# A change to a kernel

A Trainium2 kernel in Tile. Each change is traced through the code before it is run; then its result is given, and at the end why.

## The inputs

From the reference program:

~~~python
D_MODEL = 4096
BATCH = 1
SEQ = 256
DEPTH = 1
A_KDIM = 128
A_VDIM = 128
A_WIDTH = D_MODEL // 2
A_HEADS = A_WIDTH // A_VDIM
A_KWIDTH = A_HEADS * A_KDIM
CHUNK = 64
B_HEAD_DIM = 128
B_WIDTH = D_MODEL // 2
B_HEADS = B_WIDTH // (2 * B_HEAD_DIM)
B_QK_WIDTH = B_HEADS * 2 * B_HEAD_DIM
Q_BLOCK = 128
NORM_EPS = 1e-6
SUBLN_EPS = 1e-5
NEG_INF = -1e30
kernel_name = "hgrn2_diffattn_gated_hybrid"
_drawn_inputs = setup_inputs
def setup_inputs(seed: int = 0) -> dict:
    key = jax.random.key(seed)
    ks = jax.random.split(key, 16)
    n_in = 2 * A_KWIDTH + 2 * A_WIDTH + 2 * B_QK_WIDTH + 2 * B_WIDTH + 2 * D_MODEL
    f32 = jnp.float32
    return {
        "x": jax.random.normal(ks[0], (BATCH, SEQ, D_MODEL), f32),
        "norm_w": 1.0 + 0.02 * jax.random.normal(ks[1], (DEPTH, D_MODEL), f32),
        "w_in": jax.random.normal(ks[2], (DEPTH, D_MODEL, n_in), f32) * D_MODEL ** -0.5,
        "lower_bound_table": 1.0 + 0.1 * jax.random.normal(ks[3], (DEPTH + 1, A_KWIDTH), f32),
        "hgrn_norm_w": 1.0 + 0.02 * jax.random.normal(ks[4], (DEPTH, A_VDIM), f32),
        "lambda_q1": 0.1 * jax.random.normal(ks[5], (DEPTH, B_HEAD_DIM), f32),
        "lambda_k1": 0.1 * jax.random.normal(ks[6], (DEPTH, B_HEAD_DIM), f32),
        "lambda_q2": 0.1 * jax.random.normal(ks[7], (DEPTH, B_HEAD_DIM), f32),
        "lambda_k2": 0.1 * jax.random.normal(ks[8], (DEPTH, B_HEAD_DIM), f32),
        "subln_w": 1.0 + 0.02 * jax.random.normal(ks[9], (DEPTH, 2 * B_HEAD_DIM), f32),
        "w_branch_a": jax.random.normal(ks[10], (DEPTH, A_WIDTH, D_MODEL), f32) * A_WIDTH ** -0.5,
        "w_branch_b": jax.random.normal(ks[11], (DEPTH, B_WIDTH, D_MODEL), f32) * B_WIDTH ** -0.5,
        "w_out": jax.random.normal(ks[12], (DEPTH, D_MODEL, D_MODEL), f32) * D_MODEL ** -0.5,
        "final_w": 1.0 + 0.02 * jax.random.normal(ks[13], (D_MODEL,), f32),
    }
def setup_inputs(seed=0):
    import zlib
    import numpy as np
    out = dict(_drawn_inputs(seed))
    spreads = {}
    factors = {'norm_w': 3.172,
     'hgrn_norm_w': 8.0,
     'lambda_q1': 2.817,
     'lambda_k2': 8.0,
     'subln_w': 8.0,
     'final_w': 2.882}
    for name, (base, spread) in spreads.items():
        noise = np.random.default_rng([zlib.crc32(name.encode()), seed]).standard_normal(out[name].shape)
        drawn = base * np.exp(spread * noise) if base else spread * noise
        out[name] = __import__('jax').numpy.asarray(drawn.astype(out[name].dtype))
    for name, factor in factors.items():
        out[name] = (out[name] * factor).astype(out[name].dtype)
    return out
~~~

## The kernel

This version passes the check below. Parts that the changes do not touch are left out, as marked.

~~~python
from collections import deque
from contextlib import ExitStack
import concourse.bass as bass
import concourse.tile as tile
from concourse import mybir
from concourse.masks import make_identity
from concourse._compat import with_exitstack
F32 = mybir.dt.float32
F32R = mybir.dt.float32r
AF = mybir.ActivationFunctionType
ALU = mybir.AluOpType
AX = mybir.AxisListType
PSUM = bass.MemoryType.PSUM
DRAM = bass.MemoryType.DRAM
P = 128
D = 4096
S = 256
KT = D // P
CHUNK = 64
NCH = S // CHUNK
# ... lines 21 to 25 left out
NORM_EPS = 1e-6
SUBLN_EPS = 1e-5
NEG = -1e30
LAM_INIT = 0.2
SCALE = 128 ** -0.5
PIECE = 2048
LOAD_AHEAD = 3
# ... lines 33 to 39 stand in the diff
    nc = tc.nc
    act, dve, pool, pe = nc.scalar, nc.vector, nc.gpsimd, nc.tensor
    const = ctx.enter_context(tc.tile_pool(name="const", bufs=1))
    uy = ctx.enter_context(tc.tile_pool(name="uy", bufs=8))
# ... lines 44 to 52 stand in the diff
    warm = const.tile([P, 1], F32, name="warm")
    dve.memset(warm, 0.0)
    act.activation(warm, warm, AF.Copy)
    idle = const.tile([P, 512], mybir.dt.bfloat16, name="idle")
    dve.memset(idle, 0.0)
    ps_idle = acc.tile([P, 512], F32, name="ps_idle", tag="acc")
    for _ in range(10):
        pe.matmul(ps_idle, idle[:, :P], idle, start=True, stop=True)
    nw_sb = const.tile([P, KT], F32, name="nw_sb")
    pool.dma_start(nw_sb, nw)
    ident = const.tile([P, P], F32, name="ident")
    make_identity(nc, ident)
    ones = const.tile([P, P], F32, name="ones")
    pool.memset(ones, 1.0)
    eps_a = const.tile([P, 1], F32, name="eps_a")
    pool.memset(eps_a, NORM_EPS)
    eps_b = const.tile([P, 1], F32, name="eps_b")
    pool.memset(eps_b, SUBLN_EPS)
# ... lines 71 to 81 stand in the diff
                t = wraw.tile([P, PIECE], F32, name="w", tag="w")
                self.raw[i] = t
                self.loaded += 1
                if i > 1:
                    m = HALF if i < HEAD else PIECE
                    for c in range(0, PIECE, m):
# ... lines 88 to 118 stand in the diff
        q.dma_start(t[:, k : k + n], xT[:, 4 * c + k : 4 * c + k + n, :])
    def split_u(c, t, ut, ks=range(4)):
        for k in ks:
            kt = 4 * c + k
            act.activation(ut[:, k, 0, :], t[:, k, :], AF.Copy, scale=nw_sb[:, kt : kt + 1])
            dve.scalar_tensor_tensor(
                ut[:, k, 1, :], t[:, k, :], nw_sb[:, kt : kt + 1], f32(ut[:, k, 0, :]),
                op0=ALU.mult, op1=ALU.subtract,
            )
    rstd = const.tile([P, 2], F32, name="rstd")
    rstd_bc = const.tile([P, S], F32, name="rstd_bc")
    ssq_x = const.tile([P, 2, 4], F32, name="ssq_x")
    def x_square(i, t):
        r, c = i // 4, i % 4
        nc.sync.dma_start(t, x[r * P : (r + 1) * P, c * 1024 : (c + 1) * 1024])
        act.activation(t, t, AF.Square, accum_out=ssq_x[:, r, c : c + 1])
    def x_rstd():
        ms = const.tile([P, 2], F32, name="ms")
        dve.tensor_reduce(ms, ssq_x, axis=AX.X, op=ALU.add)
        act.activation(ms, ms, AF.Sqrt, scale=1.0 / D, bias=eps_a)
        dve.reciprocal(rstd, ms)
        for t in range(2):
            dve.tensor_scalar(rstd_bc[:, t * P : (t + 1) * P], ident, rstd[:, t : t + 1], None, op0=ALU.mult)
    def x_rstd_bc():
        ps = mx.tile([P, 512], F32, name="ps_r", tag="mx")
        pe.matmul(ps[:, :S], ones, rstd_bc, start=True, stop=True)
        act.activation(rstd_bc, ps[:, :S], AF.Copy)
    todo = deque()
    def step():
        if todo:
            f = todo.popleft()
            if f is not None:
                f()
    def mm_stat(ps, wh, wl, ut, k, first, last):
        pe.matmul(ps, wh, ut[:, k].rearrange("p a s -> p (a s)"), start=first, stop=False)
        pe.matmul(ps[:, :S], wl, ut[:, k, 0, :], start=False, stop=last)
    def sum_halves(ps, dst=None):
        t = gp.tile([P, S], F32, name="half", tag="gt")
        act.activation(t, ps[:, S:], AF.Copy)
        dst = t if dst is None else dst
        dve.tensor_tensor(dst, ps[:, :S], t, op=ALU.add)
        return dst
    def scaled(ps, dst):
# ... lines 162 to 177 stand in the diff
    def stat_unit(m, done):
        st = {}
        def fn(n, hi, lo):
            if n == 0:
                st["ps"] = acc.tile([P, 512], F32, name="ps_s", tag="acc")
            for k in range(8):
                kt = 8 * n + k
                mm_stat(st["ps"], hi[:, k * P : (k + 1) * P], lo[:, k * P : (k + 1) * P],
                        u[kt // 4], kt % 4, kt == 0, kt == KT - 1)
            if n == 3:
                done(st["ps"])
        add([w_stat[m, 0], w_stat[m, 1]], fn)
    def kout_unit(b, done, pre=None):
        st = {}
        def fn(n, hi, lo):
            if n == 0:
                st["ps"] = [acc.tile([P, 512], F32, name=f"ps_k{j}", tag="acc") for j in range(4)]
            if pre:
                pre(n)
            for j in range(4):
                for k in range(2):
                    o = k * 512 + j * P
                    kt = 2 * n + k
                    mm_stat(st["ps"][j], hi[:, o : o + P], lo[:, o : o + P], u[kt // 4], kt % 4, kt == 0, kt == KT - 1)
            if n == 15:
                for j in range(4):
                    done(j, st["ps"][j])
        add([w_mov[b, n] for n in range(8)], fn)
    def mov_mm(ps, ut, k, wh, wl, first, last, ts=(0, 1)):
        for t in ts:
            uh = ut[:, k, 0, t * P : (t + 1) * P]
            ul = ut[:, k, 1, t * P : (t + 1) * P]
            pe.matmul(ps[t], uh, wh, start=first, stop=False)
            pe.matmul(ps[t], uh, wl, start=False, stop=False)
            pe.matmul(ps[t], ul, wh, start=False, stop=last)
    def mov_unit(srcs, src_tiles, done, start=None):
        st = {}
        def fn(n, hi, lo):
            if n == 0:
                st["ps"] = [acc.tile([P, 512], F32, name=f"ps_m{t}", tag="acc") for t in range(2)]
                if start:
                    start(st)
            for k in range(2):
                kt = 2 * n + k
                mov_mm(st["ps"], src_tiles[kt // 4], kt % 4, hi[:, k * 512 : (k + 1) * 512],
                       lo[:, k * 512 : (k + 1) * 512], kt == 0, kt == KT - 1)
# ... lines 224 to 261 stand in the diff
    slw_sb = const.tile([P, 2], F32, name="slw_sb")
    nlam = const.tile([P, 1], F32, name="nlam")
    cmask = const.tile([P, S], F32, name="cmask")
    o_dram = [dram.tile([P, 4, S], F32, name=f"o_dram{g}") for g in range(8)]
    g_dram = [[dram.tile([P, 512], F32, name=f"g_dram{b}_{t}") for t in range(2)] for b in range(16)]
    def tables():
        t2 = const.tile([P, 2, A_HEADS], F32, name="t2")
# ... lines 269 to 275 left out
        for r in range(2):
            dve.tensor_tensor(t2[:, r, :], t2[:, r, :], mxt, op=ALU.subtract)
        act.activation(t2, t2, AF.Exp)
        dve.tensor_tensor(mxt, t2[:, 0, :], t2[:, 1, :], op=ALU.add)
        dve.reciprocal(mxt, mxt)
        dve.tensor_tensor(lb, t2[:, 0, :], mxt, op=ALU.mult)
        dve.tensor_scalar(oml, lb, -1.0, 1.0, op0=ALU.mult, op1=ALU.add)
        pr = const.tile([P, 2], F32, name="pr")
        dve.tensor_tensor(pr, lv[:, 0:2], lv[:, 2:4], op=ALU.mult)
        ps = mx.tile([P, 512], F32, name="ps_l", tag="mx")
        pe.matmul(ps[:, 0:2], ones, pr, start=True, stop=True)
        act.activation(pr, ps[:, 0:2], AF.Exp)
        dve.tensor_tensor(nlam, pr[:, 1:2], pr[:, 0:1], op=ALU.subtract)
        dve.tensor_scalar(nlam, nlam, LAM_INIT, None, op0=ALU.subtract)
        dve.tensor_scalar(slw_sb, slw_sb, 1.0 - LAM_INIT, None, op0=ALU.mult)
        pool.memset(cmask, 1.0)
        pool.memset(cmask.rearrange("p (c s) -> p c s", s=CHUNK)[:, :, 0:1], 0.0)
    with tc.tile_pool(name="tmp", bufs=1) as tmp:
        dist = tmp.tile([P, S], F32, name="dist")
        def big(tag):
            return tmp.tile([P, 4, S], F32, name=tag, tag=tag)
# ... lines 297 to 300 left out
        def rows(t):
            return fl(t).rearrange("p (t c) -> p t c", t=2)
        def finish(T, seg, eps, scale, slot):
            n = 1024 // seg
            o, sq, g = T["o"], T["sq"], T["g"]
            def stats():
                ss = tmp.tile([P, n], F32, name="ss", tag="ss", bufs=2)
                dve.tensor_reduce(ss, fl(sq).rearrange("p (n c) -> p n c", c=seg), axis=AX.X, op=ALU.add)
                act.activation(ss, ss, AF.Sqrt, scale=1.0 / seg, bias=eps)
                dve.reciprocal(ss, ss)
                T["ss"] = ss
            def gate():
                sg = big("sg")
                act.activation(fl(sg), fl(g), AF.Sigmoid)
                pool.tensor_tensor(fl(sg), fl(sg), fl(g), op=ALU.mult)
                T["silu"] = sg
            def apply():
                o3 = fl(o).rearrange("p (n c) -> p n c", c=seg)
                dve.tensor_tensor(o3, o3, T["ss"].unsqueeze(2).to_broadcast([P, n, seg]), op=ALU.mult)
                dve.tensor_tensor(fl(o), fl(o), fl(T["silu"]), op=ALU.mult)
            def turn():
                oT = big("oT")
                for tb in range(2):
                    ps = mx.tile([P, 4, P], F32, name="ps_t", tag="mx")
                    for j in range(4):
                        pe.transpose(ps[:, j], rows(o)[:, tb, j * P : (j + 1) * P], ident)
                    c = slice(tb * P, (tb + 1) * P)
                    if len(scale) == 1:
                        act.activation(oT[:, :, c], ps, AF.Copy, scale=scale[0])
                    else:
                        for i in range(2):
                            act.activation(oT[:, i::2, c], ps[:, i::2], AF.Copy, scale=scale[i])
                pool.dma_start(o_dram[slot], oT)
            return [gate, stats, apply, turn]
        def rows_done(T, k, then):
            def d(st):
                t = T[k] = big(k)
                for i in range(2):
                    act.activation(rows(t)[:, i], st["ps"][i], AF.Copy, scale=rstd[:, i : i + 1])
                todo.extend(then)
            return d
        def hgrn_group(g):
# ... lines 343 to 345 left out
            heads = slice(g * HPG, (g + 1) * HPG)
            def chunks(t):
                return t.rearrange("p h (c s) -> p h c s", s=CHUNK)
            def s1a():
                z, sg = T["z"], big("sg")
                act.activation(fl(sg), fl(z), AF.Sigmoid)
                act.activation(fl(z), fl(z), AF.Sigmoid, scale=-1.0)
# ... lines 353 to 397 left out
            def pv(tb):
                def f():
# ... lines 400 to 408 left out
                    pf = ps.rearrange("p h c -> p (h c)")
# ... lines 410 to 434 left out
            if g == 0:
# ... lines 436 to 442 left out
                for k in range(2):
                    load_x(1, xt[1], 2 * k, 2)
                    stream.load_part(1, 1024 * k, 1024)
                load_x(2, xt[2])
                split_u(0, xt.pop(0), u[0])
            for j in range(HPG):
                stat_unit(g * HPG + j, q_done(j))
            mov_unit([w_mov[12 + g, n] for n in range(8)], u, rows_done(T, "g", []))
            mov_unit([w_mov[4 + g, n] for n in range(8)], u, rows_done(T, "v", [pv(0), pv(1), end]))
        def attn_group(g):
            T = {}
            T["q"], T["k"] = big("q"), big("z")
            def soft(hh):
                def f():
                    H = g * BHPG + hh
                    q, k = T["q"], T["k"]
                    bias = tmp.tile([P, S], F32, name="bias", tag="bias")
                    slope = 2.0 ** (-8.0 * (H + 1.0) / B_HEADS)
                    dve.tensor_scalar(bias, dist, -slope, None, op0=ALU.mult)
                    pool.affine_select(bias[:, P:S], bias[:, P:S], pattern=[[-1, P]], base=0,
                                       channel_multiplier=1, compare_op=ALU.is_ge, fill=NEG)
                    e0 = tmp.tile([P, 2, P], F32, name="e0", tag=f"e0{hh}")
                    e1 = tmp.tile([P, 2, S], F32, name="e1", tag=f"e1{hh}")
                    for qb, e in ((0, e0), (1, e1)):
                        n = P * (qb + 1)
                        ps = mx.tile([P, 512], F32, name="ps_s2", tag="mx")
# ... lines 469 to 472 left out
                        bb = bias[:, S - n : S]
                        for i in range(2):
                            dve.scalar_tensor_tensor(e[:, i], p3[:, i], SCALE, bb, op0=ALU.mult, op1=ALU.add)
                        nm = tmp.tile([P, 2], F32, name="nm", tag="nm", bufs=4)
                        sm = tmp.tile([P, 2], F32, name="sm", tag="sm", bufs=4)
                        dve.tensor_reduce(nm, e, axis=AX.X, op=ALU.max, negate=True)
                        for i in range(2):
                            act.activation(e[:, i], e[:, i], AF.Exp, bias=nm[:, i : i + 1], accum_out=sm[:, i : i + 1])
                        dve.reciprocal(sm, sm)
                        dve.tensor_tensor(sm[:, 1:2], sm[:, 1:2], nlam, op=ALU.mult)
                        dve.tensor_scalar(e[:, 1], e[:, 1], sm[:, 1:2], None, op0=ALU.mult)
                        dve.scalar_tensor_tensor(e[:, 0], e[:, 0], sm[:, 0:1], e[:, 1], op0=ALU.mult, op1=ALU.add)
                    T["e", hh] = (e0, e1)
                return f
            def transp(hh):
                def f():
                    e0, e1 = T["e", hh]
                    ps = mx.tile([P, 512], F32, name="ps_at", tag="mx")
                    pe.transpose(ps[:, 0:P], e0[:, 0, :], ident)
                    pe.transpose(ps[:, P:S], e1[:, 0, 0:P], ident)
                    pe.transpose(ps[:, S : S + P], e1[:, 0, P:S], ident)
                    aT = tmp.tile([P, 3 * P], F32, name="aT", tag=f"aT{hh}")
                    act.activation(aT, ps[:, : 3 * P], AF.Copy)
                    T["aT", hh] = aT
                return f
            def pv(hh):
                def f():
                    if hh == 0:
                        T["o"], T["sq"] = big("o"), big("sq")
                    aT, v = T["aT", hh], rows(T["v"])
                    c = slice(hh * 256, (hh + 1) * 256)
                    ps = mx.tile([P, 2, 256], F32, name="ps_pv", tag="mx")
                    pe.matmul(ps[:, 0], aT[:, 0:P], v[:, 0, c], start=True, stop=True)
                    pe.matmul(ps[:, 1], aT[:, P:S], v[:, 0, c], start=True, stop=False)
                    pe.matmul(ps[:, 1], aT[:, S : S + P], v[:, 1, c], start=False, stop=True)
                    act.activation(rows(T["o"])[:, :, c], ps, AF.Copy)
                    act.activation(rows(T["sq"])[:, :, c], ps, AF.Square)
                return f
            def end():
                todo.extend(finish(T, 256, eps_b, [slw_sb[:, 0:1], slw_sb[:, 1:2]], 4 + g))
            def q_done(j):
                return lambda ps: scaled(ps, T["q"][:, j])
            def k_done(j):
                def d(ps):
                    scaled(ps, T["k"][:, j])
                    if j == 3:
                        todo.extend([soft(0), soft(1), transp(0), transp(1)])
# ... lines 520 to 524 left out
            mov_unit([w_mov[16 + g, n] for n in range(8)], u, rows_done(T, "g", []))
            mov_unit([w_mov[8 + g, n] for n in range(8)], u, rows_done(T, "v", [pv(0), pv(1), end]))
        pool.iota(dist, pattern=[[-1, S]], base=P, channel_multiplier=1, allow_small_or_imprecise_dtypes=True)
        XTAG = ("o", "sq", "g", "oT")
        xt = {c: big(XTAG[c]) for c in range(3)}
        todo.extend([None, None, tables, None])
        todo.extend([lambda i=i: x_square(i, big(XTAG[i % 2])) for i in range(8)])
        todo.extend([x_rstd, x_rstd_bc])
        for g in range(A_GROUPS):
            hgrn_group(g)
            run()
# ... lines 536 to 666 stand in the diff
    return w.reshape(k // 2048, 16, P, n // P, P).transpose(3, 0, 2, 1, 4).reshape(n // P, k // 2048, P, PIECE)
def _mov(w):
    k, n = w.shape
    return w.reshape(k // 512, 4, P, n // 512, 512).transpose(3, 0, 2, 1, 4).reshape(n // 512, k // 512, P, PIECE)
def _wide(w):
    k, n = w.shape
    w = w.reshape(k // 256, 2, P, n // 1024, 2, 512).transpose(3, 0, 2, 1, 4, 5).reshape(n // 1024, k // 256, P, 4, 512)
    return w[:, :, :, [1, 0, 2, 3]].reshape(n // 1024, k // 256, P, PIECE)
def kernel(x, norm_w, w_in, lower_bound_table, hgrn_norm_w, lambda_q1, lambda_k1,
           lambda_q2, lambda_k2, subln_w, w_branch_a, w_branch_b, w_out, final_w):
# ... lines 677 to 679 left out
    a = {n: np.asarray(v) for n, v in dict(
        x=x, norm_w=norm_w, w_in=w_in, lbt=lower_bound_table, hnw=hgrn_norm_w, lq1=lambda_q1, lk1=lambda_k1,
        lq2=lambda_q2, lk2=lambda_k2, slw=subln_w, wa=w_branch_a, wb=w_branch_b, wo=w_out, fw=final_w).items()}
    w = a["w_in"][0]
    c = [0, 2048, 4096, 6144, 8192, 10240, 12288, 14336, 16384, 20480, 24576]
    aq, af, ai, ag, bq, bk, bv, bg, ga, gb = (w[:, c[i] : c[i + 1]] for i in range(10))
    ins = {
        "xT": a["x"][0].T.reshape(KT, P, S).transpose(1, 0, 2),
        "x": a["x"][0],
        "nw": a["norm_w"][0].reshape(KT, P).T,
        "w_stat": np.concatenate([_stat(t) for t in (aq, bq, bk)]),
# ... lines 691 to 697 stand in the diff
        "slw": a["slw"].reshape(2, P).T,
        "fw": a["fw"],
    }
    ins = {n: np.ascontiguousarray(v) for n, v in ins.items()}
    nc = bacc.Bacc("TRN2", target_bir_lowering=False, num_devices=1)
    aps = [nc.dram_tensor(f"in_{n}", v.shape, mybir.dt.from_np(v.dtype), kind="ExternalInput").ap() for n, v in ins.items()]
    o = nc.dram_tensor("out_0", _OUT, F32, kind="ExternalOutput").ap()
    with tile.TileContext(nc) as tc:
        trunk_kernel(tc, *aps, o)
    r = run_bass_kernel_spmd(nc, [{f"in_{n}": v for n, v in ins.items()}], core_ids=[0])
    return r.results[0]["out_0"].reshape(1, S, D)
~~~

## The check

Each version is built for the chip and then run in the instruction-level simulator with its race detector on. The run must end, and the outputs must be finite and agree with the reference within bounds. A version can fail by a data race, a semaphore race, a deadlock, NaN or inf, wrong values, a read of memory that it has not written, or a refusal by the build. The simulator fills memory that was never written with NaN and refuses most reads of bytes that still belong to an earlier tile. Tile gives a tile its slot at its first write; tiles of one tag take their slots in the order in which the code first writes them, while other ready work may be reordered; a deadlock over slots is found when the kernel is built.

## Change 1, to the kernel above

~~~diff
--- before.py
+++ after.py
@@ -33,7 +33,6 @@
 HALF = PIECE // 2
 SPLIT_AHEAD = 3
 HEAD = 4
-KEEP = 10
 AHEAD = 100
 @with_exitstack
 def trunk_kernel(ctx, tc, xT, x, nw, w_stat, w_mov, w_gate, w_branch, w_out, lbt, hnw, lamv, slw, fw, out):
@@ -44,9 +43,10 @@
     wraw = ctx.enter_context(tc.tile_pool(name="wraw", bufs=3))
     whi = ctx.enter_context(tc.tile_pool(name="whi", bufs=4))
     wlo = ctx.enter_context(tc.tile_pool(name="wlo", bufs=4))
-    gp = ctx.enter_context(tc.tile_pool(name="gp", bufs=4))
-    acc = ctx.enter_context(tc.tile_pool(name="acc", bufs=4, space=PSUM))
-    mx = ctx.enter_context(tc.tile_pool(name="mx", bufs=4, space=PSUM))
+    gp = ctx.enter_context(tc.tile_pool(name="gp", bufs=6))
+    early = ctx.enter_context(ExitStack())
+    acc = early.enter_context(tc.tile_pool(name="acc", bufs=4, space=PSUM))
+    mx = early.enter_context(tc.tile_pool(name="mx", bufs=4, space=PSUM))
     dram = ctx.enter_context(tc.tile_pool(name="dram", bufs=1, space=DRAM))
     def f32(ap):
         return ap.bitcast(F32)
@@ -71,11 +71,22 @@
     class Stream:
         def __init__(self):
             self.src = []
+            self.kind = []
+            self.chunks = []
+            self.first = []
             self.raw = {}
             self.split = {}
-            self.keep = {}
             self.loaded = 0
             self.done = 0
+            self.ring = [(whi, wlo)]
+            self.at = 0
+            self.ahead = SPLIT_AHEAD
+        def append(self, src, kind):
+            i = len(self.src)
+            self.src.append(src)
+            self.kind.append(kind)
+            self.first.append(len(self.chunks))
+            self.chunks.extend((i, c) for c in range(4 if kind == "S" else 2))
         def load_to(self, n):
             while self.loaded < min(n, len(self.src)):
                 i = self.loaded
@@ -88,31 +99,45 @@
                         self.load_part(i, c, m)
         def load_part(self, i, c, n):
             nc.sync.dma_start(self.raw[i][:, c : c + n], self.src[i][:, c : c + n])
+        def tiles(self):
+            a, b = self.ring[self.at % len(self.ring)]
+            self.at += 1
+            hi = a.tile([P, HALF], F32R, name="hi", tag="hi")
+            lo = b.tile([P, HALF], F32R, name="lo", tag="lo")
+            return hi, lo
+        def sums(self, i):
+            w = self.raw[i]
+            t = self.raw[i, "T"] = self.tp.tile([P, 1536], F32, name="wt", tag="wt")
+            dve.tensor_tensor(w[:, 0:512], w[:, 0:512], w[:, 512:1024], op=ALU.add)
+            dve.tensor_tensor(t[:, 0:512], w[:, 0:512], w[:, 1536:2048], op=ALU.subtract)
+            dve.tensor_tensor(
+                t[:, 512:1536].rearrange("p (a c) -> p a c", a=2), w[:, 512:1536].rearrange("p (a c) -> p a c", a=2),
+                t[:, 0:512].unsqueeze(1).to_broadcast([P, 2, 512]), op=ALU.subtract,
+            )
         def split_to(self, n):
-            while self.done < min(n, 2 * len(self.src)):
-                i = self.done
-                self.load_to(i // 2 + 1)
-                t = self.raw[i // 2]
-                if i % 2:
-                    del self.raw[i // 2]
-                t = t[:, (i % 2) * HALF : (i % 2 + 1) * HALF]
-                if i in self.keep:
-                    hi, lo = self.keep.pop(i)
-                else:
-                    hi = whi.tile([P, HALF], F32R, name="hi", tag="hi")
-                    lo = wlo.tile([P, HALF], F32R, name="lo", tag="lo")
-                m = HALF // 2 if i < HEAD else HALF
+            while self.done < min(n, len(self.chunks)):
+                i, c = self.chunks[self.done]
+                self.load_to(i + 1)
+                hi, lo = self.tiles()
                 with tc.high_priority(AHEAD):
-                    for c in range(0, HALF, m):
-                        act.activation(hi[:, c : c + m], t[:, c : c + m], AF.Copy)
-                        dve.tensor_tensor(lo[:, c : c + m], t[:, c : c + m], f32(hi[:, c : c + m]), op=ALU.subtract)
-                self.split[i] = (hi, lo)
+                    if self.kind[i] == "S" and c == 0:
+                        self.sums(i)
+                    t = self.raw[i] if c < 2 else self.raw[i, "T"]
+                    o = (c % 2) * HALF
+                    w = HALF if c < 3 else 512
+                    m = HALF // 2 if i < HEAD // 2 else w
+                    for k in range(0, w, m):
+                        act.activation(hi[:, k : k + m], t[:, o + k : o + k + m], AF.Copy)
+                        dve.tensor_tensor(lo[:, k : k + m], t[:, o + k : o + k + m], f32(hi[:, k : k + m]), op=ALU.subtract)
+                if c == (3 if self.kind[i] == "S" else 1):
+                    del self.raw[i]
+                    self.raw.pop((i, "T"), None)
+                self.split[self.done] = (hi, lo)
                 self.done += 1
         def take(self, i):
-            self.split_to(2 * i + SPLIT_AHEAD)
-            yield self.split.pop(2 * i)
-            self.split_to(2 * i + 1 + SPLIT_AHEAD)
-            yield self.split.pop(2 * i + 1)
+            for n in range(self.first[i], self.first[i] + (4 if self.kind[i] == "S" else 2)):
+                self.split_to(n + self.ahead)
+                yield self.split.pop(n)
     stream = Stream()
     u = [uy.tile([P, 4, 2, S], F32R, name="u", tag="uy") for _ in range(8)]
     def load_x(c, t, k=0, n=4, q=nc.sync):
@@ -162,16 +187,18 @@
         t = sum_halves(ps)
         dve.tensor_tensor(dst, t, rstd_bc, op=ALU.mult)
     plan = []
-    def add(srcs, fn):
+    def add(srcs, fn, kinds=None, post=None):
         for n, s in enumerate(srcs):
-            stream.src.append(s)
-            plan.append((n, fn))
+            stream.append(s, kinds[n] if kinds else "P")
+            plan.append((n, fn, kinds, post))
     def run():
         for i in range(run.at, len(plan)):
-            n, fn = plan[i]
+            n, fn, kinds, post = plan[i]
             stream.load_to(i + LOAD_AHEAD)
             for r, (hi, lo) in enumerate(stream.take(i)):
-                fn(2 * n + r, hi, lo)
+                fn((n, r) if kinds else 2 * n + r, hi, lo)
+            if post:
+                post(n)
             step()
         run.at = len(plan)
     run.at = 0
@@ -224,38 +251,123 @@
             if n == 15:
                 done(st)
         add(srcs, fn)
-    def wide_unit(srcs, src_tiles, done):
-        st = {}
-        last = 2 * len(srcs) - 1
-        def cols(r, n):
-            c = n if r % 2 else 1 - n
-            return slice(c * 512, (c + 1) * 512)
+    ORDER = (("P1", "p5"), (0, 1), ("P6", "P7"), (2,))
+    def block(t, n):
+        return 2 * t + n
+    def wide_unit(srcs, kinds, pf, sf, bank, final, post=None, tail=1, kt0=0):
+        last = len(srcs) - 1
+        left = {}
+        for kind in kinds:
+            for b in (("P1", "p5", "P6", "P7", 0, 1, 2) if kind == "S" else (0, 0, 1, 1, 2, 2, 3, 3)):
+                left[b] = left.get(b, 0) + 3
+        mixed = "S" in kinds
+        ps, sb, held, todo_b = {}, {}, {}, []
+        def mm(b, uh, ul, wh, wl):
+            if b not in ps:
+                ps[b] = bank(b)
+                first = True
+            else:
+                first = False
+            for a, w in ((uh, wh), (uh, wl), (ul, wh)):
+                left[b] -= 1
+                pe.matmul(ps[b], a, w, start=first, stop=left[b] == 0)
+                first = False
+            if left[b] == 0:
+                todo_b.append(b)
+                with tc.high_priority(AHEAD):
+                    flush()
+        def flush():
+            while True:
+                for b in todo_b:
+                    if b in (0, 1, 2, 3) and mixed and ("c", b) not in sb:
+                        continue
+                    break
+                else:
+                    return
+                todo_b.remove(b)
+                evict(b)
+        def evict(b):
+            if b in (0, 1, 2, 3):
+                final(b // 2, b % 2, ps[b], sb.get(("c", b)))
+                return
+            t = sb[b] = gp.tile([P, 512], F32, name="ut", tag="gt")
+            if b == "P1":
+                act.activation(t, ps[b], AF.Copy)
+                sb["c", 0] = t
+            elif b == "p5":
+                act.activation(t, ps[b], AF.Copy)
+            elif b == "P6":
+                dve.tensor_tensor(t, ps[b], sb["P1"], op=ALU.add)
+            else:
+                dve.tensor_tensor(t, ps[b], sb["P6"], op=ALU.add)
+                sb["c", 2] = t
+                dve.tensor_tensor(sb["P6"], sb["p5"], sb["P6"], op=ALU.subtract)
+                sb["c", 1] = sb["P6"]
+                dve.tensor_tensor(sb["p5"], sb["p5"], t, op=ALU.subtract)
+                sb["c", 3] = sb["p5"]
+        def plain(n, c, hi, lo, blocks):
+            kt = kt0 + 2 * n + c
+            for t, m in blocks:
+                o = 512 * (m if c else 1 - m)
+                uh, ul = (pf[kt // 4][:, kt % 4, a, t * P : (t + 1) * P] for a in range(2))
+                mm(block(t, m), uh, ul, hi[:, o : o + 512], lo[:, o : o + 512])
         def fn(r, hi, lo):
-            if r == 0:
-                st["ps"] = [[acc.tile([P, 512], F32, name="ps_w", tag="acc") for _ in range(2)] for _ in range(2)]
-            ps = st["ps"]
-            if r < last - 1:
-                for n in range(2):
-                    c = cols(r, n)
-                    mov_mm([ps[t][n] for t in range(2)], src_tiles[r // 4], r % 4, hi[:, c], lo[:, c], r == 0, False)
+            n, c = r
+            if kinds[n] == "S":
+                for i, b in enumerate(ORDER[c]):
+                    t = {"P1": (0, 0), 0: (0, 1), 2: (1, 1)}.get(b)
+                    if t:
+                        kt = kt0 + 2 * n + t[1]
+                        uh, ul = (pf[kt // 4][:, kt % 4, a, t[0] * P : (t[0] + 1) * P] for a in range(2))
+                    else:
+                        s = {"p5": 0, "P6": 1, "P7": 2, 1: 3}[b]
+                        uh, ul = (sf[n][:, s, a, :] for a in range(2))
+                    i = {0: 1 - i}.get(c, i)
+                    mm(b, uh, ul, hi[:, i * 512 : (i + 1) * 512], lo[:, i * 512 : (i + 1) * 512])
                 return
-            st[r] = hi, lo
-            if r < last:
+            if n <= last - tail:
+                plain(n, c, hi, lo, [(0, 0), (0, 1), (1, 0), (1, 1)])
                 return
-            for n in range(2):
-                for t in range(2):
-                    for k in (last - 1, last):
-                        hi, lo = st[k]
-                        c = cols(k, n)
-                        mov_mm({t: ps[t][n]}, src_tiles[k // 4], k % 4, hi[:, c], lo[:, c], False, k == last, (t,))
-                    done(t, n, ps[t][n])
-        add(srcs, fn)
-    def gate_unit(q):
-        def done(t, n, ps):
-            g = gp.tile([P, 512], F32, name="gt", tag="gt")
-            act.activation(g, ps, AF.Sigmoid, scale=rstd[:, t : t + 1])
+            held[r] = hi, lo
+            if n < last or c == 0:
+                return
+            for blocks in ([[(t, m)] for t in range(2) for m in range(2)] if tail == 1
+                           else [[(t, m) for m in range(2)] for t in range(2)]):
+                for (k, c2), w in held.items():
+                    plain(k, c2, *w, blocks)
+        add(srcs, fn, kinds, post)
+    PLAIN = ["P"] * 16
+    def mix(n, s):
+        return ["S" if i in s else "P" for i in range(n)]
+    def gate_unit(q, kinds, sf, bank, scale=None, post=None):
+        def final(t, n, ps, g):
+            if g is None:
+                g = gp.tile([P, 512], F32, name="gt", tag="gt")
+                act.activation(g, ps, AF.Sigmoid, scale=rstd[:, t : t + 1] if scale else 1.0)
+            else:
+                dve.tensor_tensor(g, ps, g, op=ALU.add)
+                act.activation(g, g, AF.Sigmoid)
             pool.dma_start(g_dram[2 * q + n][t], g)
-        wide_unit([w_gate[q, n] for n in range(16)], u, done)
+        wide_unit([w_gate[q, n] for n in range(16)], kinds, u, sf, bank, final, post)
+    def s_form(pool_, f):
+        s = gp.tile([P, 4, P], F32, name="s", tag="gt")
+        a11, a21, a12, a22 = (f[:, k, t * P : (t + 1) * P] for k in range(2) for t in range(2))
+        dve.tensor_tensor(s[:, 0], a21, a22, op=ALU.add)
+        dve.tensor_tensor(s[:, 1], s[:, 0], a11, op=ALU.subtract)
+        dve.tensor_tensor(s[:, 2], a21, a11, op=ALU.subtract)
+        dve.tensor_tensor(s[:, 3], a12, s[:, 1], op=ALU.subtract)
+        t = pool_.tile([P, 4, 2, P], F32R, name="sf", tag="sf")
+        act.activation(t[:, :, 0, :], s, AF.Copy)
+        dve.tensor_tensor(t[:, :, 1, :], s, f32(t[:, :, 0, :]), op=ALU.subtract)
+        return t
+    def p_form(ut, k, f):
+        act.activation(ut[:, k : k + 2, 0, :], f, AF.Copy)
+        dve.tensor_tensor(ut[:, k : k + 2, 1, :], f, f32(ut[:, k : k + 2, 0, :]), op=ALU.subtract)
+    def joined(n):
+        f = gp.tile([P, 2, S], F32, name="f", tag="gt")
+        t, k = u[n // 2], 2 * (n % 2)
+        dve.tensor_tensor(f, f32(t[:, k : k + 2, 0, :]), f32(t[:, k : k + 2, 1, :]), op=ALU.add)
+        return f
     lb = const.tile([P, A_HEADS], F32, name="lb")
     oml = const.tile([P, A_HEADS], F32, name="oml")
     hnw_sb = const.tile([P, 1], F32, name="hnw_sb")
@@ -536,131 +648,188 @@
         for g in range(4):
             attn_group(g)
             run()
-        gate_unit(0)
+        def norm(n):
+            f = joined(n)
+            dve.tensor_tensor(f, f, rstd_bc.unsqueeze(1).to_broadcast([P, 2, S]), op=ALU.mult)
+            p_form(u[n // 2], 2 * (n % 2), f)
+        gate_unit(0, PLAIN, None, lambda b: acc.tile([P, 512], F32, name="ps_w", tag="acc"), scale=True, post=norm)
         run()
         while todo:
             step()
-    with tc.tile_pool(name="op", bufs=1) as op:
-        oh = [op.tile([P, 4, 2, S], F32R, name=f"oh{g}") for g in range(8)]
-        def o_load(g, a):
-            t = op.tile([P, 2, S], F32, name="ol", tag="gl", bufs=4)
-            nc.sync.dma_start(t, o_dram[g][:, 2 * a : 2 * a + 2])
-            return t
-        def o_split(g, a, t):
-            c = slice(2 * a, 2 * a + 2)
-            act.activation(oh[g][:, c, 0, :], t, AF.Copy)
-            dve.tensor_tensor(oh[g][:, c, 1, :], t, f32(oh[g][:, c, 0, :]), op=ALU.subtract)
-        ol = {}
-        for g in range(8):
-            for a in range(2):
-                todo.extend([lambda i=(g, a): ol.update({i: o_load(*i)}), None, None, lambda i=(g, a): o_split(*i, ol.pop(i))])
-        for q in range(1, 8):
-            gate_unit(q)
-        y = []
-        def branch_unit(q):
-            rows, g = {}, {}
-            def g_load(br):
-                for n in range(2):
-                    for t in range(2):
-                        gl = g[t, n] = op.tile([P, 512], F32, name="gl", tag="gl", bufs=4)
-                        nc.sync.dma_start(gl, g_dram[8 * br + 2 * q + n][t])
-            def a_done(t, n, ps):
-                r = rows[t, n] = gp.tile([P, 512], F32, name="yr", tag="gt")
-                dve.tensor_tensor(r, ps, g[t, n], op=ALU.mult)
-            def b_done(t, n, ps):
-                r, gl = rows[t, n], g[t, n]
-                dve.tensor_tensor(gl, ps, gl, op=ALU.mult)
-                dve.tensor_tensor(r, r, gl, op=ALU.add)
-                todo.append(lambda: turn(t, n))
-            def turn(t, n):
-                if t == 0:
-                    y.append(uy.tile([P, 4, 2, S], F32R, name="y", tag="uy"))
-                yt = y[2 * q + n]
-                ps = mx.tile([P, 4, P], F32, name="ps_y", tag="mx")
-                for j in range(4):
-                    pe.transpose(ps[:, j], rows[t, n][:, j * P : (j + 1) * P], ident)
-                c = slice(t * P, (t + 1) * P)
-                act.activation(yt[:, :, 0, c], ps, AF.Copy)
-                dve.tensor_tensor(yt[:, :, 1, c], ps, f32(yt[:, :, 0, c]), op=ALU.subtract)
-            todo.extend([lambda: g_load(0)] + [None] * 7 + [lambda: g_load(1)])
-            wide_unit([w_branch[0, q, n] for n in range(8)], oh[:4], a_done)
-            wide_unit([w_branch[1, q, n] for n in range(8)], oh[4:], b_done)
-        for q in range(4):
-            run()
-            branch_unit(q)
-        run()
-    with tc.tile_pool(name="hp", bufs=1) as hp:
-        hbuf = hp.tile([P, 2, D], F32, name="hbuf")
-        ssq = hp.tile([P, 2, 8], F32, name="ssq_h")
-        before = hp.tile([P, 2], F32, name="before")
-        def block_io(b):
-            c = slice(b * 512, (b + 1) * 512)
-            xr = hp.tile([P, 2, 512], F32, name="xr", tag="xr", bufs=2)
-            pool.dma_start(xr, x[:, c].rearrange("(t p) c -> p t c", p=P))
-            fwt = hp.tile([P, 512], F32, name="fwt", tag="fwt", bufs=2)
-            pool.dma_start(fwt, fw[None, c].to_broadcast([P, 512]))
-            return xr, fwt
-        def h_done(b, io, t, ps):
-            xr, fwt = io
-            hs = hbuf[:, t, b * 512 : (b + 1) * 512]
-            dve.tensor_tensor(hs, ps, xr[:, t], op=ALU.add)
-            act.activation(xr[:, t], hs, AF.Square, accum_out=ssq[:, t, b : b + 1])
-            pool.tensor_tensor(hs, hs, fwt, op=ALU.mult)
-        def out_rows(t):
-            r = hp.tile([P, 1], F32, name="r_h", tag="r_h", bufs=2)
-            act.activation(r, ssq[:, t, 7:8], AF.Sqrt, scale=1.0 / D, bias=before[:, t : t + 1])
-            dve.reciprocal(r, r)
-            c = 0
-            for n, on_act in ((512, 0), (512, 1), (1024, 0), (1024, 1), (1024, 0)):
-                hs = hbuf[:, t, c : c + n]
-                if on_act:
-                    act.activation(hs, hs, AF.Copy, scale=r)
-                else:
-                    dve.tensor_scalar(hs, hs, r, None, op0=ALU.mult)
-                nc.sync.dma_start(out[t * P : (t + 1) * P, c : c + n], hs)
-                c += n
-        def out_unit(b):
-            def start(st):
-                st["io"] = block_io(b)
-            def done(st):
+    early.close()
+    psb = ctx.enter_context(tc.tile_pool(name="psb", bufs=1, space=PSUM))
+    whi2 = ctx.enter_context(tc.tile_pool(name="whi2", bufs=3))
+    wlo2 = ctx.enter_context(tc.tile_pool(name="wlo2", bufs=3))
+    stream.tp = ctx.enter_context(tc.tile_pool(name="wt", bufs=1))
+    sp = ctx.enter_context(tc.tile_pool(name="sp", bufs=8))
+    op = ctx.enter_context(tc.tile_pool(name="op", bufs=4))
+    stream.ring = [(whi, wlo)] * 4 + [(whi2, wlo2)] * 3
+    stream.ahead = 5
+    def bank(b, names=(0, 1, 2, 3, "P1", "p5", "P6", "P7")):
+        return psb.tile([P, 512], F32, name="ps_w", tag=f"b{names.index(b)}")
+    def bank2(b):
+        return bank(("P1", "p5", "P6", "P7")[b])
+    SPLIT = (0, 2, 4, 6, 8, 10, 12, 14)
+    us = {}
+    def u_sums(n):
+        if n in SPLIT:
+            us[n] = s_form(sp, joined(n))
+    oh, ol = [], {}
+    def o_load(n):
+        t = ol[n] = gp.tile([P, 2, S], F32, name="ol", tag="gt")
+        nc.sync.dma_start(t, o_dram[n // 2][:, 2 * (n % 2) : 2 * (n % 2) + 2])
+    def o_split(n):
+        if n % 2 == 0:
+            oh.append(uy.tile([P, 4, 2, S], F32R, name="oh", tag="uy"))
+        p_form(oh[n // 2], 2 * (n % 2), ol.pop(n))
+    def o_next(n):
+        if n % 2:
+            o_load(n - 1)
+            o_load(n)
+        if n > 1 and n % 2 == 0:
+            o_split(n - 2)
+            o_split(n - 1)
+    def o_end():
+        o_split(14)
+        o_split(15)
+    gate_unit(1, PLAIN, None, bank, post=u_sums)
+    for q in range(2, 7):
+        gate_unit(q, mix(16, SPLIT), us, bank)
+    gate_unit(7, PLAIN, None, bank, post=o_next)
+    y, ys, yl = [], {}, {}
+    y_dram = [dram.tile([P, 4, S], F32, name=f"y_dram{b}") for b in range(8)]
+    def y_load(n):
+        t = yl[n] = gp.tile([P, 2, S], F32, name="yl", tag="gt")
+        pool.dma_start(t, y_dram[n // 2][:, 2 * (n % 2) : 2 * (n % 2) + 2])
+    def y_split(n):
+        if n % 2 == 0:
+            y.append(uy.tile([P, 4, 2, S], F32R, name="y", tag="uy"))
+        f = yl.pop(n)
+        p_form(y[n // 2], 2 * (n % 2), f)
+        if n in Y_SPLIT:
+            ys[n] = s_form(sp, f)
+    Y_SPLIT = (0, 2, 4, 6, 8, 10, 12)
+    def y_next(n):
+        if n > 0:
+            y_split(n - 1)
+        y_load(n)
+    def branch_unit(q):
+        rows, g = {}, {}
+        def g_load(br):
+            for n in range(2):
                 for t in range(2):
-                    h_done(b, st["io"], t, st["ps"][t])
-            mov_unit([w_out[b, n] for n in range(8)], y, done, start)
-        def last_unit(b):
-            st = {"kept": []}
-            def mms(t, n, hi, lo):
-                for k in range(2):
-                    kt = 2 * n + k
-                    mov_mm(st["ps"], y[kt // 4], kt % 4, hi[:, k * 512 : (k + 1) * 512],
-                           lo[:, k * 512 : (k + 1) * 512], kt == 0, kt == KT - 1, t)
-            def fn(n, hi, lo):
+                    gl = g[t, n] = op.tile([P, 512], F32, name="gl", tag=("fw", "xr")[n], bufs=2)
+                    nc.sync.dma_start(gl, g_dram[8 * br + 2 * q + n][t])
+        def a_final(t, n, ps, _):
+            if n == 0:
+                r = sp.tile([P, 2, 512], F32, name="rows", tag="sf")
+                rows[t, 0], rows[t, 1] = r[:, 0], r[:, 1]
+            dve.tensor_tensor(rows[t, n], ps, g[t, n], op=ALU.mult)
+        def b_final(t, n, ps, _):
+            r, gl = rows[t, n], g[t, n]
+            dve.tensor_tensor(gl, ps, gl, op=ALU.mult)
+            dve.tensor_tensor(r, r, gl, op=ALU.add)
+            todo.append(lambda: turn(t, n))
+        def turn(t, n):
+            ps = psb.tile([P, 4, P], F32, name="ps_y", tag=f"b{2 * t + n}")
+            for j in range(4):
+                pe.transpose(ps[:, j], rows[t, n][:, j * P : (j + 1) * P], ident)
+            yt = gp.tile([P, 4, P], F32, name="yt", tag="gt")
+            act.activation(yt, ps, AF.Copy)
+            pool.dma_start(y_dram[2 * q + n][:, :, t * P : (t + 1) * P], yt)
+        def post(n):
+            if n == 0:
+                g_load(0)
+                if q == 0:
+                    o_end()
+        def post_b(n):
+            if n == 0:
+                g_load(1)
+            if q == 3:
+                y_next(n)
+        wide_unit([w_branch[0, q, n] for n in range(8)], PLAIN[:8], oh, None, bank2, a_final, post)
+        wide_unit([w_branch[1, q, n] for n in range(8)], PLAIN[:8], oh, None, bank, b_final, post_b, kt0=16)
+    for q in range(4):
+        branch_unit(q)
+    hp = ctx.enter_context(tc.tile_pool(name="hp", bufs=1))
+    ssq = hp.tile([P, 2, 8], F32, name="ssq_h")
+    before = hp.tile([P, 2], F32, name="before")
+    h_dram = [dram.tile([P, 2, 2, 512], F32, name=f"h_dram{b}") for b in range(3)]
+    hb = {}
+    last_rows = {}
+    def out_rows(t):
+        r = hp.tile([P, 1], F32, name="r_h", tag="r_h", bufs=2)
+        dve.tensor_reduce(r, ssq[:, t, 6:8], axis=AX.X, op=ALU.add)
+        act.activation(r, r, AF.Sqrt, scale=1.0 / D, bias=before[:, t : t + 1])
+        dve.reciprocal(r, r)
+        parts = [(3072, last_rows[t, 0], 0), (3584, last_rows[t, 1], 1)]
+        parts += [(1024 * q, hb[q][:, t * 1024 : (t + 1) * 1024], q % 2) for q in range(3)]
+        for c, hs, on_act in parts:
+            if on_act:
+                act.activation(hs, hs, AF.Copy, scale=r)
+            else:
+                dve.tensor_scalar(hs, hs, r, None, op0=ALU.mult)
+            nc.sync.dma_start(out[t * P : (t + 1) * P, c : c + hs.shape[1]], hs)
+    def out_unit(q):
+        xr, fwt = {}, {}
+        def io(n):
+            for m in range(2):
+                b = 2 * q + m
+                c = slice(b * 512, (b + 1) * 512)
+                fwt[m] = op.tile([P, 512], F32, name="fwt", tag="fw", bufs=2)
+                pool.dma_start(fwt[m], fw[None, c].to_broadcast([P, 512]))
+        def io_x(t):
+            for m in range(2):
+                b = 2 * q + m
+                xr[t, m] = op.tile([P, 512], F32, name="xr", tag="xr", bufs=2)
+                nc.sync.dma_start(xr[t, m], x[t * P : (t + 1) * P, b * 512 : (b + 1) * 512])
+        def final(t, n, ps, tile_):
+            b = 2 * q + n
+            xt = xr[t, n]
+            if tile_ is None:
+                tile_ = gp.tile([P, 512], F32, name="h", tag="gt")
+                dve.tensor_tensor(tile_, ps, xt, op=ALU.add)
+            else:
+                dve.tensor_tensor(tile_, ps, tile_, op=ALU.add)
+                dve.tensor_tensor(tile_, tile_, xt, op=ALU.add)
+            act.activation(xt, tile_, AF.Square, accum_out=ssq[:, t, b : b + 1])
+            dve.tensor_tensor(tile_, tile_, fwt[n], op=ALU.mult)
+            if q < 3:
+                pool.dma_start(h_dram[q][:, t, n], tile_)
+            else:
+                last_rows[t, n] = tile_
+                if n == 1:
+                    out_rows(t)
+            if t == 0 and n == 1:
+                io_x(1)
+        def post(n):
+            if n == 10:
+                io(n)
+                io_x(0)
+            if q == 0:
                 if n == 0:
-                    st["ps"] = [acc.tile([P, 512], F32, name=f"ps_m{t}", tag="acc") for t in range(2)]
-                    st["io"] = block_io(b)
-                if n == 4:
-                    dve.tensor_reduce(before, ssq[:, :, 0:7], axis=AX.X, op=ALU.add)
+                    y_split(7)
+                if n < 4:
+                    y_load(8 + n)
+                if 0 < n < 5:
+                    y_split(7 + n)
+                if 6 <= n < 10:
+                    y_load(6 + n)
+                if 6 < n < 11:
+                    y_split(5 + n)
+            if q == 3:
+                if n in (2, 4, 6):
+                    i = n // 2 - 1
+                    hb[i] = uy.tile([P, 2048], F32, name="hb", tag="uy")
+                    pool.dma_start(hb[i], h_dram[i].rearrange("p t n c -> p (t n c)"))
+                if n == 9:
+                    dve.tensor_reduce(before, ssq[:, :, 0:6], axis=AX.X, op=ALU.add)
                     dve.tensor_scalar(before, before, 1.0 / D, NORM_EPS, op0=ALU.mult, op1=ALU.add)
-                if n < KEEP:
-                    mms((0, 1), n, hi, lo)
-                    return
-                mms((0,), n, hi, lo)
-                st["kept"].append((n, hi, lo))
-                if n < 15:
-                    return
-                h_done(b, st["io"], 0, st["ps"][0])
-                out_rows(0)
-                for a in st["kept"]:
-                    mms((1,), *a)
-                h_done(b, st["io"], 1, st["ps"][1])
-                out_rows(1)
-            i = 2 * len(stream.src)
-            for n in range(KEEP, 12):
-                stream.keep[i + n] = (hp.tile([P, HALF], F32R, name=f"khi{n}"), hp.tile([P, HALF], F32R, name=f"klo{n}"))
-            add([w_out[b, n] for n in range(8)], fn)
-        for b in range(7):
-            out_unit(b)
-        last_unit(7)
-        run()
+        kinds = PLAIN if q == 0 else mix(16, Y_SPLIT)
+        wide_unit([w_out[q, n] for n in range(16)], kinds, y, ys, bank if q else bank2, final, post, 3 if q == 3 else 1)
+    for q in range(4):
+        out_unit(q)
+    run()
 _OUT = (S, D)
 def _stat(w):
     k, n = w.shape
@@ -691,7 +860,7 @@
         "w_mov": np.concatenate([_mov(t) for t in (af, ai, bv, ag, bg)]),
         "w_gate": np.concatenate([_wide(ga), _wide(gb)]),
         "w_branch": np.stack([_wide(a["wa"][0]), _wide(a["wb"][0])]),
-        "w_out": _mov(a["wo"][0]),
+        "w_out": _wide(a["wo"][0]),
         "lbt": a["lbt"].reshape(2, A_HEADS, P).transpose(2, 0, 1),
         "hnw": a["hnw"].reshape(P, 1),
         "lamv": np.concatenate([a[n] for n in ("lq1", "lq2", "lk1", "lk2")]).T,
~~~

### Trace

**Step 1. The hunks.**
- Constants: `KEEP` goes.
- Pools: `gp` 4→6; `acc`, `mx` move into `early`.
- `Stream`: piece kinds, 2 chunks ("P") or 4 ("S"), a `ring` of tile pools, `sums` and its `wt` tile.
- `add`/`run`: kinds and a `post` hook.
- `wide_unit`: a seven-product form, banks keyed by block; `s_form`, `p_form`, `joined`.
- Tail: `norm` rewrites `u`; new pools `psb`, `whi2`, `wlo2`, `wt`, `sp`; `op`, `hp` opened anew with other tiles; `y_dram`, `h_dram`; `out_unit` uses wide pieces.
- Host: `w_out` by `_wide`.

**Step 2. Weight layout.** `_wide` yields (k,n) blocks permuted `[1, 0, 2, 3]`: slots B12, B11, B21, B22. `plain` uses `o = 512 * (m if c else 1 - m)`: c=0, m=0 gives 512, B11; c=1, m=0 gives 0, B21. Correct. The shape of `w_out` is (4,16,128,2048), matching `w_out[q, n]`, q<4, n<16.

**Step 3. Do the seven products give the right result?** `sums`: w0=B11+B12; t0=w0−B22; then (B11,B21)−t0 gives t1=B22−B12 and t2=B21−t0. `s_form`: s0=a21+a22, s1=s0−a11, s2=a21−a11, s3=a12−s1.
`ORDER` pairs: P1=a11·B11 (i swapped at c=0), p5=s0·w0, block 0 = a12·B21, block 1 = s3·B22, P6=s1·t0, P7=s2·t1, block 2 = a22·t2.
This is Winograd's form with the second column negated. U2=P1+P6 and U3=U2+P7. C11=P1+block 0; C12=p5−U2+block 1; C21=U3+block 2; C22=p5−U3. `evict` writes exactly these, and `sb["P6"]` becomes p5−U2 before `sb["p5"]` is overwritten. Signs agree.

**Step 4. Can `final(0,0)` overwrite P1 before P6 reads it?** `sb["c", 0]` is the P1 tile, edited in place by `final`. Block 0 closes only at `left[0] == 0`. The last S piece is 14 (or 12) and piece 15 is "P", so all four products are evicted first. Counts: each P gives a block 6, each S gives seven keys 3; `mm` subtracts 3. Start is on the first matmul of each bank only, one group per bank, so no two groups that use the first flag are open at once in one bank × quadrant, as the Trainium skill's PSUM page requires.

**Step 5. Split chunks.** For S, c=2 reads `wt`[0:1024], c=3 its [1024:1536] with w=512; the unwritten half of that `hi` is not read, as `ORDER[3]` has one entry. `wt` has one buffer; the next `sums` comes after the earlier c=3 split in code.
Ring: in phase one, 4 slots, ahead 3; a held pair h,h+1 with splits to h+3 makes 4 live. Phase two has 7; held pair with ahead 5: h..h+5, 6 live. Last unit, tail 3: chunks of 13, 14, 15, exactly 6, with nothing after. Any seven consecutive turns take four `whi` and three `whi2`. At the phase change the earlier chunks have all been consumed, so the offset of `at` does no harm.
`wraw`: at piece i's second P chunk the split reaches first+5, piece i+2; three buffers. An S piece reaches less far.

**Step 6. `norm` rewriting `u`.** Post n of gate 0 rewrites kt 2n,2n+1 after their matmuls, including the held pair at n=15. Gate 0 scales by `rstd`; gates 1 to 7 use 1.0 on normalized `u`. `rstd_bc` varies along s, which is the free axis of `u`. Gate 1's `u_sums` fills `us` for 0,2..14 before gate 2 reads it.

**Step 7. `uy` slots.** Eight `u` fill the pool. `oh[0]` is first written at gate 7, n=2; u[0] was last read at n=1. `oh[7]` is written in `o_end`, after gate 7. `y[0]` comes in branch b of q=3, n=1, with oh[0..3] finished in branch a. y[3] is written at n=5; y[4] at out 0, n=1, after oh[4] is done. `hb[0]` at out 3, n=2 needs y[0], read at n=0,1; likewise 4 and 6. No wait on a later reader.

**Step 8. Order of the `y` data.** The four q=3 turns run after branch b piece 7 and out 0 pieces 0, 1, 2. Loads of 12..15 occur at n=6..9, later; loads 8..11 are q=2 rows. y_split(12) is at n=7 and (15) at n=10; reads come at 12 and 15. `y_split(7)` at n=0 uses the load from branch b, n=7. All defined before use.

**Step 9. `sp`, `gp`, `op`.** `sp` holds 8 `us`, dead after gate 6; then two `rows` per branch. At out 0, n=1: five `ys` plus two rows, 7; the sixth `ys` comes at n=3, after the turns end at n=2, the seventh at n=7. `gp` holds at most four product tiles, and no other long-lived `gt` tile overlaps them. In out 3 those become `last_rows`. `op` has two slots per tag: `g_load(1)` comes after `a_final` read the first gates; `io_x(1)` follows the t=0 squares.

**Step 10. PSUM.** `early.close()` frees 8 banks before `psb` takes 8. Branch a uses b4..b7, branch b b0..b3, turns b0..b3 during the next a; for q=3 out 0 uses `bank2`, so turns stay clear. Each eviction has one PSUM input; GpSimd gets DMA only.

**Step 11. SBUF in bytes, final phase.** uy 65536, wraw 24576, whi+wlo 32768, gp 12288, whi2+wlo2 24576, wt 6144, sp 32768, op 8192: 206848. Named const tiles come to about 5.0 KB: idle, rstd_bc, cmask 3072; ident, ones 1024; the rest below about 900 when padded. hp adds about 160. Sum near 212000, against the ≈208 KiB (212992) that the Trainium skill's SBUF page gives. About 1 KB remains; some const lines are left out, so this stays the weakest point.

**Step 12. Output.** `before` sums blocks 0..5 at n=9, divided by D with eps; `out_rows` adds 6 and 7 with scale 1/D. t=0's blocks finish before `out_rows(0)`. `hb` layout (t n c) matches the slice t*1024. Columns 3072, 3584 and 1024q cover 4096. `g_dram` indices 8br+2q+n match the gate writers.

**Step 13. Weighing.** No certain fault was met. The riskiest new access is the in-place reuse of the P1/p5/P6/P7 tiles, closed by piece 15 being plain so that `left[b]` empties last. The residual risk is the narrow SBUF total. The forecast is a pass.

Verdict before the run: it passes the check (chance of passing: 81 in 100).

### Result

The version passed the check. It also gave the right result on a Trainium2 chip.

## Why change 1 passed

A near version deadlocked:

~~~text
DeadlockException: Deadlock detected!
Tile gl_16833 (needed by I-16834, InstDMACopy from kernel.py::722) is waiting for a slot of tag 'gl' (without tag= or offset=, a tile's tag is its name) of pool 'op' (bufs=4); all of that tag's slots are held by gl_16540, gl_16542, gl_16544, gl_16546.
Tile hi_17471 (needed by I-17473, InstActivation from kernel.py::130) is waiting for a slot of tag 'hi' (without tag= or offset=, a tile's tag is its name) of pool 'whi' (bufs=4); all of that tag's slots are held by hi_17337, hi_17353, hi_17371, hi_17375.
[cut]
~~~

From that version to this one:

~~~diff
--- before.py
+++ after.py
@@ -719,10 +719,11 @@
             for n in range(2):
                 for t in range(2):
-                    gl = g[t, n] = op.tile([P, 512], F32, name="gl", tag="gl")
+                    gl = g[t, n] = op.tile([P, 512], F32, name="gl", tag=("fw", "xr")[n], bufs=2)
                     nc.sync.dma_start(gl, g_dram[8 * br + 2 * q + n][t])
         def a_final(t, n, ps, _):
-            gl = g[t, n]
-            dve.tensor_tensor(gl, ps, gl, op=ALU.mult)
-            rows[t, n] = gl
+            if n == 0:
+                r = sp.tile([P, 2, 512], F32, name="rows", tag="sf")
+                rows[t, 0], rows[t, 1] = r[:, 0], r[:, 1]
+            dve.tensor_tensor(rows[t, n], ps, g[t, n], op=ALU.mult)
         def b_final(t, n, ps, _):
             r, gl = rows[t, n], g[t, n]
@@ -776,10 +777,10 @@
                 b = 2 * q + m
                 c = slice(b * 512, (b + 1) * 512)
-                fwt[m] = op.tile([P, 512], F32, name="fwt", tag="gl")
+                fwt[m] = op.tile([P, 512], F32, name="fwt", tag="fw", bufs=2)
                 pool.dma_start(fwt[m], fw[None, c].to_broadcast([P, 512]))
         def io_x(t):
             for m in range(2):
                 b = 2 * q + m
-                xr[t, m] = op.tile([P, 512], F32, name="xr", tag="gl")
+                xr[t, m] = op.tile([P, 512], F32, name="xr", tag="xr", bufs=2)
                 nc.sync.dma_start(xr[t, m], x[t * P : (t + 1) * P, b * 512 : (b + 1) * 512])
         def final(t, n, ps, tile_):
@@ -826,5 +827,5 @@
                     dve.tensor_scalar(before, before, 1.0 / D, NORM_EPS, op0=ALU.mult, op1=ALU.add)
         kinds = PLAIN if q == 0 else mix(16, Y_SPLIT)
-        wide_unit([w_out[q, n] for n in range(16)], kinds, y, ys, bank, final, post, 3 if q == 3 else 1)
+        wide_unit([w_out[q, n] for n in range(16)], kinds, y, ys, bank if q else bank2, final, post, 3 if q == 3 else 1)
     for q in range(4):
         out_unit(q)
~~~

The easiest place to break is the gate tiles crossing from branch a to branch b. In `branch_unit`, `g_load(1)` needs four fresh tiles while branch a's products must live on until `b_final` and `turn`. Here `a_final` writes those products into `sp.tile([P, 2, 512], F32, name="rows", tag="sf")`. Its multiplication is therefore the last reader of the first four gates, so their two "fw" and two "xr" slots come free.

In the near version `rows[t, n] = gl` kept all four slots of tag "gl". The message shows gl_16833 waiting while gl_16540, gl_16542, gl_16544 and gl_16546 hold every slot. Line 722 is the load in `g_load`, and `g_load(1)` is the first call to find all four slots taken, by the tiles that `g_load(0)` loaded and `a_final` turned into branch a's products. The holders are released only after `b_final`, which needs the waiting load. The wait for "hi" likely follows from stalled branch work.

The message rests on this rule: a tile keeps its slot until its last access, read or write, is done.

In change 1, `bank if q else bank2` likewise keeps out unit 0 off b0..b3, which the remaining q=3 turns still need; without it a second cycle is likely (not run alone).

The trace in hindsight. The forecast was right. Steps 9 and 10 decided it: slots released by `a_final`, rows in `sp`, and `bank2` keeping the turns clear.

Step 5 is false in "An S piece reaches less far". With ahead 5 its last chunk splits up to first+7; with a P piece next, that is piece i+2 chunk 1, the same piece. Three `wraw` buffers still suffice. Its phase-one count of 4 live is also too high: gate 0's held pair are the last chunks in the stream when `run()` reaches them, so no split goes to h+3.

Step 7 is false in "y[3] is written at n=5". `y_split(6)` creates it at n=7; n=5 creates y[2]. No slot is harmed.

Step 9 is false in "five `ys` plus two rows, 7": by out 0, n=1 both t=0 turns have run, so one row tile is live and the count is 6. Eight `sp` slots suffice either way.

Step 11 rested partly on left-out const lines; the pass settles that the space fits. The chip run's right result also supports the signs of step 3.

To carry over. When a change carries an in-place product from one unit to the next, count the slots of its tag still held when the next unit's loads need theirs, and check that the holders' last reader does not depend on those loads.
